# A change to a kernel

A Trainium2 kernel in raw Bass. Each change is traced through the code before it is run; then its result is given, and at the end why.

## The inputs

From the reference program:

~~~python
D_MODEL = 1024
BATCH = 1
SEQ = 256
DEPTH = 1
GRID_W = 64
N_MEM = 256
EPS = 1e-6
ATT_HEADS = 8
ATT_KV_HEADS = 2
ATT_HEAD_DIM = 64
ATT_WIDTH = ATT_HEADS * ATT_HEAD_DIM
KV_WIDTH = ATT_KV_HEADS * ATT_HEAD_DIM
ROPE_THETA = 10000.0
Q_BLOCK = 128
SGU_GROUPS = 4
SGU_WIDTH = 512
SGU_GROUP_CH = SGU_WIDTH // SGU_GROUPS
SGU_CHUNK = 128
IN_COLS = ATT_WIDTH + 2 * KV_WIDTH + 2 * SGU_WIDTH + 2 * D_MODEL
X_HEADS = 4
X_HEAD_DIM = 128
X_WIDTH = X_HEADS * X_HEAD_DIM
N_GROUPS = 4
EXPERTS_PER_GROUP = 4
N_EXPERTS = N_GROUPS * EXPERTS_PER_GROUP
TOP_K = 2
D_EXPERT = 512
DEPTH_2 = 2
N_MIXERS = 2
SB_HEADS = 16
SB_HEAD_DIM = D_MODEL // SB_HEADS
RET_HEADS = 8
RET_QK_DIM = D_MODEL // RET_HEADS
RET_V_DIM = 2 * RET_QK_DIM
RET_CHUNK = 128
ROPE_BASE = 10000.0
N_EXPERTS_2 = 16
EXPERTS_PER_GROUP_2 = N_EXPERTS_2 // N_GROUPS
D_EXPERT_2 = D_MODEL // 2
N_SB = (DEPTH_2 + 1) // 2
N_RET = DEPTH_2 // 2
DEEPNORM_ALPHA = (2 * DEPTH_2) ** 0.25
LN_EPS = 1e-5
def setup_inputs(seed=0):
    out = dict(first_inputs(seed))
    for name, value in second_inputs(seed + 1).items():
        if name != "x":
            out[name + "_2"] = value
    return out
def setup_inputs(seed=0):
    import zlib
    import numpy as np
    out = dict(_drawn_inputs(seed))
    spreads = {}
    factors = {'b_rg': 2.683, 'ret_gn_g_2': 8.0, 'router_b_2': 8.0}
    for name, (base, spread) in spreads.items():
        noise = np.random.default_rng([zlib.crc32(name.encode()), seed]).standard_normal(out[name].shape)
        drawn = base * np.exp(spread * noise) if base else spread * noise
        out[name] = __import__('jax').numpy.asarray(drawn.astype(out[name].dtype))
    for name, factor in factors.items():
        out[name] = (out[name] * factor).astype(out[name].dtype)
    return out
~~~

## The kernel

This version passes the check below. Parts that the changes do not touch are left out, as marked.

~~~python
from contextlib import ExitStack
import concourse.bass as bass
import numpy as np
from concourse import mybir
F32 = mybir.dt.float32
F32R = mybir.dt.float32r
I32 = mybir.dt.int32
U32 = mybir.dt.uint32
ALU = mybir.AluOpType
ACT = mybir.ActivationFunctionType
AX = mybir.AxisListType.X
P = 128
SEQ = 256
NT = SEQ // P
D = 1024
KC = D // P
# ... lines 17 to 26 left out
ATT_SCALE = 64.0 ** -0.5
# ... lines 28 to 68 left out
def build(nc, A, out, stop, final_ready):
    ctx = ExitStack()
    def sb(name, shape, dt=F32):
        return ctx.enter_context(nc.sbuf_tensor(name, shape, dt))
    sems = {}
    def S(name):
        if name not in sems:
            sems[name] = ctx.enter_context(nc.semaphore(name))
        return sems[name]
# ... lines 78 to 152 left out
    turn = {"A": 0, "B": 0}
    where = {}
    POOLS = {"A": [0, 1, 2, 3], "B": [4, 5, 6, 7]}
# ... lines 156 to 171 left out
        ins.then_inc(drained[where[key][0]], 1)
    def read(eng, key):
        b, k = where[key]
        eng.wait_ge(drained[b], k)
    def k8(w, c0, n=512):
        return w[:, c0:c0 + n].rearrange("(c p) n -> p c n", p=P), KC * n
    def k4(w, r0):
        return w[r0:r0 + 512, :].rearrange("(c p) n -> p c n", p=P), PAN
    ada = [A["ada_w_2"][s // 2, s % 2] for s in range(4)]
    w_in, w_ckv, sbw, rtw = A["w_in"][0], A["w_ckv"][0], A["sb_w_in_2"][0], A["ret_w_in_2"][0]
    stream = [(("ckv", j), k8(w_ckv, 512 * j)) for j in range(2)]
    IN = [("q", 0, 512), ("kv", 512, 256), ("su", 768, 512), ("sv", 1280, 512), ("ga0", 1792, 512),
# ... lines 184 to 191 stand in the diff
    stream += [(("cq", 0), k8(A["w_cq"][0], 0)), (("co", 0), k4(A["w_co"][0], 0))]
    stream += [(("moe", 0), None)]
    stream += [(("sb", j), k8(sbw, 512 * j)) for j in range(6)]
    stream += [(("sb_out", j), k4(A["sb_w_out_2"][0], 512 * j)) for j in range(2)]
    stream += [(("moe", 1), None)]
    stream += [(("ret", j), k8(rtw, 512 * j)) for j in range(12)]
    stream += [(("ret_out", j), k4(A["ret_w_out_2"][0], 512 * j)) for j in range(4)]
    stream += [(("moe", 2), None)]
    MOE_W = [(A["w_gate"][0], A["w_up"][0], A["w_down"][0])] + [
        (A["moe_w_gate_2"][i], A["moe_w_up_2"][i], A["moe_w_down_2"][i]) for i in range(2)]
    stream = [x for key, src in stream for x in [(key, src)] + ada_panels(ADA_AFTER.get(key, ()))]
    if stop:
# ... lines 204 to 256 left out
    GQT, GKT, GV = zv(10496, 4, SEQ), zv(11520, 2, SEQ), zv(12032, NT, P)
# ... lines 258 to 284 left out
    RANK = RT[:, 0:32].rearrange("p (t e) -> p t e", t=NT)
    COMB = RT[:, 32:64].rearrange("p (t e) -> p t e", t=NT)
    SELT = RT[:, 64:96].rearrange("p (t e) -> p t e", t=NT)
    RKX = RT[:, 96:98]
    B_XG, B_TR, B_GU, B_Y = 4, 5, 6, 7
    def m(L, name):
        return S(f"m{L}_{name}")
    def wait_expert(eng, L, name, v):
        v = v + L * (NE - 1 if name == "scat" else NE)
        if not isinstance(v, int) or v > 0:
            eng.wait_ge(S("expert_" + name), v)
    def wait_pair(eng, L, name, v):
# ... lines 297 to 303 stand in the diff
            return nc.tensor.matmul(o, l, r, start=start, stop=stop, skip_group_check=True)
        def transposes(key, src, chunks):
            for j in range((chunks + 1) // 2):
                o = claim(pe, (key, j), "B")
                for c in (2 * j, 2 * j + 1):
                    if c < chunks:
                        for t in range(NT):
                            at = (c % 2) * SEQ + t * P
                            ins = nc.tensor.transpose(o[:, at:at + P], src(t, c), ident)
                fill(ins, (key, j))
        def turned(key, chunks):
            for j in range((chunks + 1) // 2):
# ... lines 316 to 378 left out
            freed_by[(key, j)] = (S("out_panel_read"), op_reads[0])
        def released(key, last):
            b, k = where[last]
            freed_by[key] = (filled[b], k)
        pending = []
        def ada_columns(n, o, row, ones):
            if to_moe(n):
                r = slice(64 * (n % 2), 64 * (n % 2) + 64)
                by8 = row.rearrange("p (i c) -> p c i", c=KC)
                for c in range(KC):
                    ins = mm(o[r, c:c + 1], by8[:, c, :], ones, True, True)
            else:
# ... lines 391 to 403 stand in the diff
            o = claim(pe, ("ada", n), pool)
            for c in range(KC):
                g = 32 * (c % 4)
                ins = mm(o[g:g + 32, :], SILC[:, c, :], w[:, c, :], c < 4, c >= 4)
            fill(ins, ("ada", n))
            released(("ada", n), ("ada", n))
            pending.append(n)
# ... lines 411 to 417 stand in the diff
                pe.wait_ge(drained[b], uses[b])
            for _ in range(n):
                mm(ps[:, b, :], ident, CST[:, 0:512], True, True)
        pe.wait_ge(S("cst_in"), 16)
        pe.wait_ge(S("vec_in"), 16 * 7)
        for i in range(2):
            o = claim(pe, ("vec", i), "B")
            r = (52, 96)[i]
            fill(nc.tensor.transpose(o[:, 0:r], VROW[0:r, i, :], CST[0:r, C_ID:C_ID + r]), ("vec", i))
        mn = Z[:, 2048:4096].rearrange("p (t d) -> p t d", t=NT)
        pe.wait_ge(S("xn_ready"), 1)
        transposes("mem", lambda t, c: mn[:, t, c * P:(c + 1) * P], KC)
        keep_warm(4)
# ... lines 431 to 435 left out
        keep_warm(3)
        turned("x", KC)
        pe.wait_ge(S("ws_in"), 16)
        o = claim(pe, ("ws", 0), "B")
# ... lines 440 to 444 left out
        def attention(tag, heads, q_at, k_at, v_at, half, fillers):
            def scores(h):
                o = claim(pe, (tag, "s", h), "B")
                for t in range(NT):
                    ins = mm(o[:, t * SEQ:(t + 1) * SEQ], q_at(h)[:, t * P:(t + 1) * P], k_at(h), t == 0, t == NT - 1)
                fill(ins, (tag, "s", h))
            def turn_probs(h):
                pe.wait_ge(S(f"{tag}_probs"), h + 1)
                o = claim(pe, (tag, "p", h), "B")
                pr = prob_buf[tag][h % 2]
                for c in range(2):
                    for t in range(NT):
                        ins = nc.tensor.transpose(o[:, c * SEQ + t * P:c * SEQ + (t + 1) * P],
                                                  pr[:, t, c * P:(c + 1) * P], ident)
                fill(ins, (tag, "p", h))
            def values(h):
                read(pe, (tag, "p", h))
                o = claim(pe, (tag, "v", h), "A")
                pt = probT_buf[tag][h % 2]
                rows = slice(64 * (h % 2), 64 * (h % 2) + 64) if half else slice(0, P)
                for c in range(2):
                    ins = mm(o[rows, 0:SEQ], v_at(h, c), pt[:, c * SEQ:(c + 1) * SEQ], c == 0, c == 1)
                fill(ins, (tag, "v", h))
            scores(0)
            for h in range(heads):
                if h + 1 < heads:
                    scores(h + 1)
                if h < len(fillers):
                    ada_panel(fillers[h], "A")
                elif h == len(fillers):
                    ada_flush("A")
                turn_probs(h)
                if h >= 1:
                    values(h - 1)
            values(heads - 1)
        pe.wait_ge(S("qk_roped"), 1)
        transposes("gq", lambda t, c: QR[:, t, c * P:(c + 1) * P], 4)
        transposes("gk", lambda t, c: KD[:, t, c * P:(c + 1) * P], 2)
        turned("gq", 4)
        turned("gk", 2)
        for t in range(NT):
            read(pe, (("in", "kv"), t))
# ... lines 487 to 493 stand in the diff
            o = claim(pe, ("sgu", t), "A")
            for g in range(4):
                ins = mm(o[:, g * P:(g + 1) * P], WST[:, g, :], SV[:, t, g * P:(g + 1) * P], True, True)
            fill(ins, ("sgu", t))
        for t in range(NT):
            read(pe, ("sgu", t))
        transposes("sg", lambda t, c: SU[:, t, c * P:(c + 1) * P], 4)
        for h in range(8):
            read(pe, ("g", "v", h))
# ... lines 503 to 518 stand in the diff
            read(pe, (("cq", 0), f))
            read(pe, (("ckv", 0), f))
        for t in range(NT):
            read(pe, (("ckv", 1), t))
        attention("c", 4, lambda h: CQT[:, h, :], lambda h: MKT[:, h, :],
                  lambda h, c: MVV[:, c, h * P:(h + 1) * P], False, [6])
        for h in range(4):
# ... lines 526 to 532 stand in the diff
                o = claim(pe, ("gate", s, h), "B")
                fill(mm(o, cst(C_ONES), GB[:, h * 512:(h + 1) * 512], True, True), ("gate", s, h))
        def moe(L):
            src = XN if L == 0 else X
            wr, nr = (WR1, 20) if L == 0 else (WR2, 16)
            if L == 0:
                pe.wait_ge(S("xn_ready"), 4)
            else:
# ... lines 541 to 546 stand in the diff
                for c in range(KC):
                    ins = mm(o[:, 32 * t:32 * t + nr], hT[:, c, t * P:(t + 1) * P], wr[:, c, :], c == 0, c == KC - 1)
            fill(ins, ("route", L))
            acc = [claim(pe, ("y", L, i), "A") for i in range(4)]
            pe.wait_ge(S("acc_zero"), L + 1)
            if L:
                gate_rows(2 * L - 1)
            for i in list(range(4)) * (2 if L else 4):
                ins = mm(acc[i], YH[0][:, 0:P], YH[0], True, False)
            ins.then_inc(m(L, "xdone"), 1)
            mm(acc[3], YH[0][:, 0:P], YH[0], True, False).then_inc(m(L, "x_gu"), 1)
            pe.wait_ge(S("chosen"), L + 1)
            o = claim(pe, ("rank", L), "B")
# ... lines 560 to 629 left out
            def expert(e, i, a, first, final):
                s = [place[("moe", L), PER * a + j][0] for j in range(PER)]
                at = [place[("moe", L), PER * a + j][1] for j in range(PER)]
# ... lines 633 to 689 left out
            gather_pair()
            turn_pair(L, 1)
            pe.wait_ge(S("table"), L + 1)
            expert(0, 0, 0, True, False)
            expert(1, 0, 1, False, False)
            with pe.Fori(1, NE // 2 - 1) as i:
                for a in range(2):
                    expert(2 * i + a, i, a, False, False)
            expert(NE - 2, NE // 2 - 1, 0, False, False)
            expert(NE - 1, NE // 2 - 1, 1, False, True)
            wait_expert(pe, L, "ye", NE)
            wait_expert(pe, L, "swt", NE)
# ... lines 702 to 714 stand in the diff
            for j in range(4, 6):
                project(("sb", j))
            for j in range(4):
                for f in range(2):
                    read(pe, (("sb", j), f))
            gate_rows(0)
            def logits(tag, j, stop):
                o = [claim(pe, (tag, 2 * j + k), "B") for k in range(2)]
                rows = [slice(64 * k, 64 * k + 64) for k in range(2)]
                for k in range(2):
                    mm(o[k][:, 0:256], SKT[rows[k], j, 0:P], SQT[rows[k], j, :], True, stop)
                for k in range(2):
# ... lines 727 to 734 stand in the diff
                    read(pe, (("sb", j), t))
            def accumulate(h):
                pe.wait_ge(S("sp"), h + 1)
                o = ps[:, where[("z2", h)][0], :]
                e = SE[:, h, :]
                mm(o[:, 0:256], cst(C_NEGU), e[:, 0:256], False, False)
                mm(o[:, 256:384], cst(C_NEGU), e[:, 256:384], False, False)
                mm(o[:, 128:256], cst(C_NEG1), e[:, 256:384], False, False)
                mm(o[:, 0:128], MASK[:, 0, :], MASK[:, 1, :], False, False)
                mm(o[:, 256:384], MASK[:, 0, :], MASK[:, 1, :], False, True).then_inc(S("logit"), 1)
            def sb_values(j):
                o = []
# ... lines 747 to 749 left out
                for k, h in enumerate((2 * j, 2 * j + 1)):
                    mm(o[k][half_rows(h), 0:256], SBV[:, 0, 64 * h:64 * h + 64], SE[:, h, 0:256], True, False)
                for k, h in enumerate((2 * j, 2 * j + 1)):
                    fill(mm(o[k][half_rows(h), 128:256], SBV[:, 1, 64 * h:64 * h + 64], SE[:, h, 256:384], False, True), ("sv", h))
            pe.wait_ge(S("mask_ready"), 1)
            logits("z2", 0, False)
            for j in range(8):
                if j < 7:
                    logits("z2", j + 1, False)
                accumulate(2 * j)
                accumulate(2 * j + 1)
                if j >= 1:
                    sb_values(j - 1)
            sb_values(7)
# ... lines 764 to 781 stand in the diff
            for j in range(6, 12):
                project(("ret", j))
            turned("rq", KC)
            turned("rk", KC)
            gate_rows(2)
            for j in range(4, 8):
                for t in range(NT):
                    read(pe, (("ret", j), t))
            def ret_scores(h):
                o = claim(pe, ("rs", h), "B")
                mm(o[:, 0:256], RKT[:, h, 0:P], RQT[:, h, :], True, False)
                fill(mm(o[:, 256:384], RKT[:, h, P:SEQ], RQT[:, h, P:SEQ], False, True), ("rs", h))
# ... lines 794 to 797 left out
                mm(o[:, 0:256], s[:, 0:128], RV[:, 0, 256 * h:256 * h + 256], True, True)
                mm(o[:, 256:512], s[:, 128:256], RV[:, 0, 256 * h:256 * h + 256], True, False)
                fill(mm(o[:, 256:512], s[:, 256:384], RV[:, 1, 256 * h:256 * h + 256], False, True), ("rv", h))
            ret_scores(0)
            for h in range(8):
                if h < 7:
                    ret_scores(h + 1)
                ret_values(h)
            for h in range(8):
                read(pe, ("rv", h))
            pe.wait_ge(S("ret_gated"), 1)
            transposes("ro", lambda t, c: RG[:, t, c * P:(c + 1) * P], 16)
# ... lines 810 to 816 stand in the diff
            assert progress[0] == len(taken)
    @block.sync
    def _(sp):
        blocks_done = [None]
        def wait_expert_read(L, e, j):
            if j == 0:
                sp.wait_ge(S("table"), L + 1)
                blocks_done[0] = sp.value_load(TBL[0:1, L, 2, bass.ds(e, 1)], min_val=1, max_val=48)
            done = blocks_done[0]
            wait_expert(sp, L, "gu" if j < 2 else "y", e + 1)
            sp.wait_ge(m(L, "x_gu" if j < 2 else "xdone"), done)
        def wait_slot(key, j):
# ... lines 829 to 832 left out
            if old[0] == "moe":
# ... lines 834 to 855 left out
        for key, src in stream:
            if key == ("ckv", 1):
                sp.dma_start(X[:, :, :], A["x"][0].rearrange("(t p) d -> p t d", p=P)).then_inc(S("x_in"), 16)
            if src:
                if key in (("sb", 3), ("ret", 3)):
                    gains(0 if key[0] == "sb" else 2)
                if key == ("ret", 3):
# ... lines 863 to 889 left out
    TURN = {
        "mem": (lambda c: VT[:, 0, V_MEM + c:V_MEM + c + 1], None), "x": (lambda c: VT[:, 0, V_MIX + c:V_MIX + c + 1], None),
        "xc": (lambda c: VT[:, 0, V_CROSS + c:V_CROSS + c + 1], None),
        ("moe", 0): (lambda c: GMOE[:, c:c + 1], None),
        "ro": (lambda c: VT[:, 0, V_GN + c:V_GN + c + 1], None),
    }
    for tag, s in (("sbx", 0), (("moe", 1), 1), ("rx", 2), (("moe", 2), 3)):
        TURN[tag] = ((lambda s: lambda c: ADA[:, 24 * s + 8 + c:24 * s + 9 + c])(s), (lambda s: lambda c: ADA[:, 24 * s + c:24 * s + c + 1])(s))
    @block.scalar
    def _(act):
# ... lines 900 to 938 left out
        def turn_split(key, chunks, at=0):
            scale, shift = TURN.get(key, (None, None))
            for j in range((chunks + 1) // 2):
                o = result(act, (key, j))
                for c in (2 * j, 2 * j + 1):
                    i = o[:, (c % 2) * SEQ:(c % 2) * SEQ + SEQ]
                    if shift:
                        ins = nc.scalar.activation(high(at + c), i, ACT.Identity, scale=scale(c), bias=shift(c))
                    elif scale:
                        ins = nc.scalar.activation(high(at + c), i, Copy, scale=scale(c))
                    else:
                        ins = nc.scalar.activation(high(at + c), i, Copy)
                ins.then_inc(S("turned_hi"), 1)
# ... lines 952 to 960 left out
        turn_split("mem", KC)
# ... lines 962 to 971 left out
        turn_split("x", KC)
# ... lines 973 to 978 left out
        for t in range(NT):
            o = result(act, (("in", "kv"), t))
            nc.scalar.activation(GV[:, t, :], o[:, 128:256], Copy)
            drain(nc.scalar.activation(QK5[:, t, 512:640], o[:, 0:128], Copy), (("in", "kv"), t))
        for nme, v, after in (("su", SU, "sv"), ("sv", SV, "ga0")):
# ... lines 984 to 986 left out
        for nme, v, h, after in (("ga0", GA, 0, "ga1"), ("ga1", GA, 1, "gb0"), ("gb0", GBT, 0, "gb1"), ("gb1", GBT, 1, None)):
# ... lines 988 to 993 left out
        def ada_copy(*ns):
            for n in ns:
                move(("ada", n), AROW[:, n % 2, :])
        def attention(tag, heads, scale, fillers):
            def exps(h):
                act.wait_ge(S(f"{tag}_max"), h + 1)
                if h >= 2:
                    result(act, (tag, "p", h - 2))
                o = result(act, (tag, "s", h))
                for t in range(NT):
                    ins = nc.scalar.activation(prob_buf[tag][h % 2][:, t, :], o[:, t * SEQ:(t + 1) * SEQ], ACT.Exp,
                                               bias=SX[:, h % 2, 0, t:t + 1], scale=scale, accum_out=SX[:, h % 2, 1, t:t + 1])
                drain(ins, (tag, "s", h))
            exps(0)
            for h in range(heads):
                if h + 1 < heads:
                    exps(h + 1)
                if h < len(fillers):
                    ada_copy(fillers[h])
# ... lines 1013 to 1023 stand in the diff
        ada_copy(4, 5)
        split_next(("cq", 0))
        turn_split("xc", KC)
        for f in range(2):
            move((("cq", 0), f), halves(CQT[:, 2 * f:2 * f + 2, :]))
        attention("c", 4, X_SCALE, [6])
        split_next(("co", 0))
        ada_copy(7, 8)
        def gate_out(s):
            for h in range(2):
                move(("gate", s, h), GB[:, h * 512:(h + 1) * 512])
        def moe(L):
            if L > 0:
                act.wait_ge(S("ada_scale"), 2 * L)
            turn_out(("moe", L), KC, lambda c: hT[:, c, :])
# ... lines 1039 to 1107 left out
                        act.wait_ge(m(L, "x_y"), b1 + j)
                        act.wait_ge(m(L, "x_swt"), b1 + j)
                        yh_out(2, m(L, "x_yh"))
            pair_rows_out(1)
            act.wait_ge(S("table"), L + 1)
            expert(0, 0, 0, False)
            expert(1, 0, 1, False)
            with act.Fori(1, NE // 2 - 1) as i:
                for a in range(2):
                    expert(2 * i + a, i, a, False)
            expert(NE - 2, NE // 2 - 1, 0, False)
            expert(NE - 1, NE // 2 - 1, 1, True)
# ... lines 1120 to 1126 stand in the diff
            turn_split("sbx", KC)
            for j in range(4):
                split_next(("sb", j + 1))
                for f in range(2):
                    q = 4 * (j % 2) + 2 * f
                    move((("sb", j), f), halves((SQT if j < 2 else SKT)[:, q:q + 2, :]), scale=(ATT_SCALE if j < 2 else 1.0))
            for j in range(4, 6):
                if j == 4:
                    split_next(("sb", 5))
                for t in range(NT):
                    move((("sb", j), t), SBV[:, t, 512 * (j - 4):512 * (j - 3)])
            gate_out(0)
# ... lines 1139 to 1147 left out
                nc.scalar.activation(g, g, ACT.Ln, bias=1.0).then_inc(S("log1p"), 1)
            def values_high(h):
                o = result(act, ("sv", h))
                r = slice(64 * (h % 2), 64 * (h % 2) + 64)
                nc.scalar.activation(HTH[r, h // 2, :], o[r, 0:SEQ], Copy).then_inc(S("sv_high"), 1)
            for h in range(16):
                act.wait_ge(S("logit"), h + 1)
                move(("z2", h), SE[:, h, :], slice(0, 384), ACT.Exp)
                if h % 2 and h >= 5:
                    values_high(h - 5)
                    values_high(h - 4)
            for h in range(12, 16):
# ... lines 1160 to 1170 stand in the diff
            turn_split("rx", KC)
            for j in range(4):
                split_next(("ret", j + 1))
                for t in range(NT):
                    move((("ret", j), t), (RQRAW if j < 2 else RKRAW)[:, t, 512 * (j % 2):512 * (j % 2) + 512])
            act.wait_ge(S("ret_roped"), 1)
            for j in range(4, 6):
# ... lines 1178 to 1184 stand in the diff
                split_next(("ret", j + 1))
                for t in range(NT):
                    move((("ret", j), t), RV[:, t, 512 * (j - 4):512 * (j - 3)])
            for j in range(8, 12):
                if j < 11:
                    split_next(("ret", j + 1))
                for t in range(NT):
                    move((("ret", j), t), RG[:, t, 512 * (j - 8):512 * (j - 7)], func=ACT.Silu)
            gate_out(2)
            split_next(("ret_out", 0))
            turn_split("ro", 16)
            for j in range(1, 4):
                split_next(("ret_out", j))
            ada_copy(22, 23)
        if NLAYER > 2:
            moe(2)
    norms = []
    @block.vector
    def _(dve):
# ... lines 1204 to 1251 left out
        def turn_split(key, chunks, at=0):
            scale, shift = TURN.get(key, (None, None))
            for j in range((chunks + 1) // 2):
                turned_banks[0] += 1
                dve.wait_ge(S("turned_hi"), turned_banks[0])
                o = result(dve, (key, j))
                if shift:
                    for c in (2 * j, 2 * j + 1):
                        ins = V.tensor_scalar(hT[:, c, :], o[:, (c % 2) * SEQ:(c % 2) * SEQ + SEQ], scale(c), shift(c), ALU.mult, ALU.add)
                    link(ins)
                    both = slice(2 * j, 2 * j + 2)
                    drain(V.tensor_tensor(HTL[:, both, :], hT[:, both, :], HTH[:, both, :].bitcast(F32), ALU.subtract), (key, j))
                    continue
                for c in (2 * j, 2 * j + 1):
                    i = o[:, (c % 2) * SEQ:(c % 2) * SEQ + SEQ]
                    hi, lo = high(at + c).bitcast(F32), low(at + c)
                    if scale:
                        ins = V.scalar_tensor_tensor(out=lo, in0=i, scalar=scale(c), in1=hi, op0=ALU.mult, op1=ALU.subtract)
                    else:
                        ins = V.tensor_tensor(lo, i, hi, ALU.subtract)
                drain(ins, (key, j))
# ... lines 1273 to 1282 left out
        turn_split("mem", KC)
        dve.wait_ge(S("x_in"), 16)
        rms_to(XN, X, S("xn_ready"))
        turn_split("x", KC)
# ... lines 1287 to 1301 left out
        def ada_sum(n):
            o = result(dve, ("adac", n))
            if to_moe(n):
                r, m = slice(64 * (n % 2), 64 * (n % 2) + 64), n % 6 // 2
                at = 24 * (n // 6) + 8 * m
                drain(V.tensor_tensor(ADA[r, at:at + 8], o[r, 0:8], ADAB[r, n // 12, m, :], ALU.add), ("adac", n))
            else:
                drain(V.tensor_tensor(ADA[:, 4 * n:4 * n + 4], o[:, 0:4], VT[:, 1, 4 * n:4 * n + 4], ALU.add), ("adac", n))
            if n % 6 == 3 or n % 6 == 5:
                read(dve, ("adac", n))
                v = ADA[:, 4 * n - 4:4 * n + 4]
                V.tensor_scalar(v, v, 1.0, None, ALU.add).then_inc(S("ada_scale" if n % 6 == 3 else "ada_set"), 1)
# ... lines 1314 to 1352 left out
        def attention(tag, heads, scale, fillers, out_rows):
            def maxima(h):
                o = result(dve, (tag, "s", h))
                link(V.tensor_reduce(SX[:, h % 2, 0, :], o.rearrange("p (t k) -> p t k", t=NT), AX, ALU.max))
                V.tensor_scalar(SX[:, h % 2, 0, :], SX[:, h % 2, 0, :], -scale, None, ALU.mult).then_inc(S(f"{tag}_max"), 1)
            def normalise(h):
                read(dve, (tag, "s", h))
                link(V.reciprocal(SX[:, h % 2, 2, :], SX[:, h % 2, 1, :]))
                for t in range(NT):
                    pr = prob_buf[tag][h % 2][:, t, :]
                    ins = V.tensor_scalar(pr, pr, SX[:, h % 2, 2, t:t + 1], None, ALU.mult)
                ins.then_inc(S(f"{tag}_probs"), 1)
            def values_out(h):
                split_values((tag, "v", h), *out_rows(h))
            maxima(0)
            for h in range(heads):
                if h + 1 < heads:
                    maxima(h + 1)
                normalise(h)
                if 1 <= h <= len(fillers):
                    ada_sum(fillers[h - 1])
                if h >= 1:
                    values_out(h - 1)
            values_out(heads - 1)
            if len(fillers) >= heads:
# ... lines 1378 to 1384 stand in the diff
            for g in range(4):
                v = SU[:, t, g * P:(g + 1) * P]
                ins = V.scalar_tensor_tensor(out=v, in0=o[:, g * P:(g + 1) * P], scalar=VT[:, 0, V_BS + g:V_BS + g + 1], in1=v, op0=ALU.add, op1=ALU.mult)
            drain(ins, ("sgu", t))
        turn_split("sg", 4, 4)
        for t in range(NT):
            for h in range(2):
                read(dve, (("in", f"ga{h}"), t))
                v = GA[:, t, 512 * h:512 * h + 512]
                drain(V.tensor_tensor(v, result(dve, ("att_out", "o", t, h)), v, ALU.mult), ("att_out", "o", t, h))
        for t in range(NT):
            for h in range(2):
                read(dve, (("in", f"gb{h}"), t))
                v, g = GBT[:, t, 512 * h:512 * h + 512], GA[:, t, 512 * h:512 * h + 512]
                drain(V.tensor_tensor(v, result(dve, ("sgu_out", "o", t, h)), v, ALU.mult), ("sgu_out", "o", t, h))
# ... lines 1400 to 1408 stand in the diff
                    v = X[:, t, 512 * h:512 * h + 512]
                    drain(V.tensor_tensor(v, result(dve, keys(t, h)), v, ALU.add), keys(t, h))
            for t in range(NT):
                for h in range(2):
# ... lines 1413 to 1421 stand in the diff
            oh = RT[:, 160:192].rearrange("p (t e) -> p t e", t=NT)
            em = RT[:, 192:224].rearrange("p (t e) -> p t e", t=NT)
            link(V.tensor_tensor(oh, bc(cst(C_GRP, 16), [NT, 16], 1), gidx.broadcast_to([P, NT, 16]), ALU.is_equal))
            link(V.tensor_tensor(em, logits, oh, ALU.mult))
            link(V.tensor_scalar(oh, oh, BIG, -BIG, ALU.mult, ALU.add))
            link(V.tensor_tensor(em, em, oh, ALU.add))
            v8 = RT[:, 232:248].rearrange("p (t e) -> p t e", t=NT)
            link([V.max(v8[:, t, :], em[:, t, :]) for t in range(NT)][-1])
            link([V.max_index(RTI[:, 1, t, :], v8[:, t, :], em[:, t, :]) for t in range(NT)][-1])
            V.tensor_tensor(RT[:, 224:226], v8[:, :, 1], v8[:, :, 0], ALU.subtract).then_inc(S("pair_logits"), 1)
        def diag(s):
            dve.wait_ge(S("ada_set"), s + 1)
            V.tensor_tensor(GB[:, :].rearrange("p (c n) -> p c n", n=P), bc(ident, [KC, P], 1),
                            ADA[:, 24 * s + 16:24 * s + 24].unsqueeze(2).broadcast_to([P, KC, P]), ALU.mult).then_inc(S("diag"), 1)
# ... lines 1436 to 1449 stand in the diff
            o = result(dve, ("route", L))[:, 0:64].rearrange("p (t e) -> p t e", t=NT)[:, :, 0:nr]
            lg = RT[:, 256:256 + 2 * nr].rearrange("p (t e) -> p t e", t=NT)
            drain(V.tensor_tensor(lg, o, bc((BR1 if L == 0 else BR2)[:, :], [NT, nr], 1), ALU.add), ("route", L))
            read(dve, ("route", L))
            g8 = RT[:, 320:336].rearrange("p (t e) -> p t e", t=NT)
            gsum, gval = RT[:, 336:338], RT[:, 338:340]
            if L == 0:
                el = lg[:, :, 4:20]
                link(V.tensor_copy(pad[:, :, 0:4], lg[:, :, 0:4]))
            else:
                el = lg
                l8 = RT[:, 340:356].rearrange("p (t e) -> p t e", t=NT)
# ... lines 1462 to 1620 left out
                if t == 0:
                    link(ins)
            ins.then_inc(S("x_ready"), 1)
            dve.wait_ge(S("x_ready"), k + 1)
        if NLAYER > 0:
            moe(0)
            residual(lambda t, h: ("y", 0, 2 * t + h))
            rstd(moments(lambda t: X[:, t, :], D, EPS_RMS, True))
            dve.wait_ge(S("gains_in"), 16)
            for t in range(NT):
                v = X[:, t, :]
                ins = V.scalar_tensor_tensor(out=v, in0=v, scalar=RS[:, 0, t:t + 1], in1=LNG[:, 0, :], op0=ALU.mult, op1=ALU.mult)
# ... lines 1633 to 1643 stand in the diff
                e = SE[:, h, :]
                link(V.scalar_tensor_tensor(out=e, in0=o[:, 0:384], scalar=0.0, in1=e, op0=ALU.max, op1=ALU.add))
                d = e.rearrange("p (b q) -> p b q", b=3)[:, 0:3:2, :]
                V.tensor_tensor(d, d, bc(cst(C_CAUSAL), [2, P], 1), ALU.mult).then_inc(S("sp"), 1)
            def values_out(h):
                dve.wait_ge(S("sv_high"), h + 1)
# ... lines 1650 to 1660 stand in the diff
                    values_out(h - 5)
                    values_out(h - 4)
            for h in range(12, 16):
                values_out(h)
            deepnorm(lambda t, h: ("sb_out", "o", t, h), 0, 1)
        if NLAYER > 1:
# ... lines 1667 to 1676 stand in the diff
                    for t in range(NT):
                        read(dve, (("ret", 2 * n + j), t))
                x = raw.rearrange("p t (h d) -> p t h d", d=P)
                y = dst.rearrange("p t (h d) -> p t h d", d=P)
                for t in range(NT):
                    cos, sin = (bc(CS2[:, i, t, :], [8, 64], 1) for i in range(2))
                    x1, x2 = x[:, t, :, 0:64], x[:, t, :, 64:128]
                    a1 = RT1[:, t, :].rearrange("p (h i) -> p h i", i=64)
                    a2 = RT2[:, t, :].rearrange("p (h i) -> p h i", i=64)
                    V.tensor_tensor(a1, x1, cos, ALU.mult)
                    link(V.tensor_tensor(a2, x2, sin, ALU.mult))
                    link(V.tensor_tensor(y[:, t, :, 0:64], a1, a2, ALU.subtract))
                    V.tensor_tensor(a1, x2, cos, ALU.mult)
                    link(V.tensor_tensor(a2, x1, sin, ALU.mult))
                    ins = V.tensor_tensor(y[:, t, :, 64:128], a1, a2, ALU.add)
                    if n == 1 and t == 1:
# ... lines 1693 to 1700 stand in the diff
            dve.wait_ge(S("decay_in"), 16)
            def decayed(h):
                if h >= 2:
                    result(dve, ("rv", h - 2))
                o = result(dve, ("rs", h))
                drain(V.tensor_tensor(SM[:, h % 2, :], o[:, 0:384], DM[:, 384 * h:384 * h + 384], ALU.mult), ("rs", h))
            def stats(h):
                o = result(dve, ("rv", h))
                return moments(lambda t: o[:, 256 * t:256 * t + 256], 256, EPS_LN, False, h % 2)
            def gated(h, k):
                rstd(k)
                for j in range(8, 12):
                    for t in range(NT):
                        read(dve, (("ret", j), t))
# ... lines 1715 to 1734 left out
            turn_split("ro", 16)
            deepnorm(lambda t, h: ("ret_out", "o", t, h), 2, 3)
        if NLAYER > 2:
            moe(2)
# ... lines 1739 to 1742 left out
    def _(pool):
# ... lines 1744 to 1782 left out
        split_low(("in", "gb0"), ("in", "gb1"), ("att_out", 0), ("sgu_out", 0), ("w_out", 0), ("w_out", 1))
        norm()
        split_low(("cq", 0), ("co", 0))
# ... lines 1786 to 1788 left out
        split_low(*[("sb", j) for j in range(6)], ("sb_out", 0), ("sb_out", 1))
# ... lines 1790 to 1792 left out
        split_low(*[("ret", j) for j in range(12)])
        for h in range(8):
            norm()
        split_low(*[("ret_out", j) for j in range(4)])
# ... lines 1797 to 1800 left out
NAMES = ['x', 'mem', 'g_mix', 'w_in', 'g_q', 'g_k', 'w_att_out', 'sgu_ln_g', 'sgu_ln_b', 'w_s', 'b_s', 'w_sgu_out', 'w_out',
# ... lines 1802 to 1805 left out
FINAL = {None: 5, ('co',): 1, ('moe', 0): 1, ('sb_out',): 2, ('moe', 1): 3, ('ret_out',): 4}
# ... lines 1807 to 1810 left out
    arrays, A = {}, {}
# ... lines 1812 to 1814 left out
        A[name] = nc.dram_tensor(f"in_{name}", a.shape, mybir.dt.from_np(a.dtype), kind="ExternalInput").ap()
# ... lines 1816 to 1819 left out
~~~

## The check

Each version is built for the chip and then run in the instruction-level simulator with its race detector on. The run must end, and the outputs must be finite and agree with the reference within bounds. A version can fail by a data race, a semaphore race, a deadlock, NaN or inf, wrong values, a read of memory that it has not written, or a refusal by the build. The simulator fills memory that was never written with NaN and refuses most reads of bytes that still belong to an earlier tile.

## Change 1, to the kernel above

~~~diff
--- before.py
+++ after.py
@@ -184,8 +184,8 @@
           ("ga1", 2304, 512), ("gb0", 2816, 512), ("gb1", 3328, 512)]
     def ada_panels(ns):
         return [(("ada", n), k8(ada[n // 6], 512 * (n % 6))) for n in ns]
-    ADA_AFTER = {("in", "gb1"): (0, 1), ("sgu_out", 0): (2, 3), ("w_out", 1): (4, 5), ("cq", 0): (6,), ("co", 0): (7, 8), ("moe", 0): (9, 10),
-                 ("sb", 5): (11, 12, 13), ("sb_out", 1): (14, 15), ("moe", 1): (16, 17, 18, 19), ("ret", 5): (20, 21), ("ret_out", 3): (22, 23)}
+    ADA_AFTER = {("in", "gb1"): (0,), ("sgu_out", 0): (1, 2, 3), ("w_out", 1): (4, 5), ("cq", 0): (6,), ("co", 0): (7, 8), ("moe", 0): (9, 10, 11),
+                 ("sb", 5): (12, 13, 14, 15), ("sb_out", 1): (16, 17), ("moe", 1): (18, 19, 20, 21), ("ret_out", 3): (22, 23)}
     stream += [(("in", n), k8(w_in, c0, w)) for n, c0, w in IN]
     stream += [(("att_out", 0), k4(A["w_att_out"][0], 0)), (("sgu_out", 0), k4(A["w_sgu_out"][0], 0))]
     stream += [(("w_out", j), k4(A["w_out"][0], 512 * j)) for j in range(2)]
@@ -297,7 +297,7 @@
         eng.wait_ge(S("pair_" + name), v + L * (NE // 2 if name == "sel" else NE))
     block = ctx.enter_context(nc.Block())
     NLAYER = sum(1 for k in order if k[0] == "moe")
-    MOE_ADA = [(9, 10), (16, 17, 18, 19)]
+    MOE_ADA = [(9, 10, 11), (18, 19, 20, 21)]
     @block.tensor
     def _(pe):
         def mm(o, l, r, start, stop):
@@ -391,13 +391,13 @@
                 for f in range(4):
                     ins = mm(o[:, f:f + 1], row[:, f * P:(f + 1) * P], ones, True, True)
             fill(ins, ("adac", n))
-        def ada_flush(pool="B"):
-            if pending:
-                n = pending.pop()
+        def ada_flush(pool="B", left=0):
+            while len(pending) > left:
+                n = pending.pop(0)
                 read(pe, ("ada", n))
                 ada_columns(n, claim(pe, ("adac", n), pool), AROW[:, n % 2, :], cst(C_PICK, 1))
         def ada_panel(n, pool="B"):
-            ada_flush(pool)
+            ada_flush(pool, 1)
             w = panel(pe, ("ada", n), 512)
             if n == 0:
                 pe.wait_ge(S("silu_c"), 1)
@@ -411,7 +411,6 @@
         def ada_panels_now(*ns):
             for n in ns:
                 ada_panel(n)
-            ada_flush()
         def keep_warm(n):
             b = POOLS["B"][turn["B"] % 4]
             if uses[b]:
@@ -487,7 +486,7 @@
         def half_rows(h):
             return slice(64 * (h % 2), 64 * (h % 2) + 64)
         attention("g", 8, lambda h: GQT[half_rows(h), h // 2, :], lambda h: GKT[half_rows(h), h // 4, :],
-                  lambda h, c: GV[:, c, 64 * (h // 4):64 * (h // 4) + 64], True, [0, 1])
+                  lambda h, c: GV[:, c, 64 * (h // 4):64 * (h // 4) + 64], True, [0])
         read(pe, ("ws", 0))
         for t in range(NT):
             pe.wait_ge(S("sv_normed"), t + 1)
@@ -503,16 +502,17 @@
         out_project("att_out", 1)
         turned("sg", 4)
         out_project("sgu_out", 1, 4)
-        ada_panels_now(2, 3)
+        ada_panels_now(1, 2, 3)
         pe.wait_ge(S("merged"), 4)
         transposes("mg", lambda t, c: GA[:, t, c * P:(c + 1) * P], KC)
+        ada_flush()
         turned("mg", KC)
         out_project("w_out", 2)
         ada_panels_now(4, 5)
-        keep_warm(2)
+        keep_warm(4)
         pe.wait_ge(S("xn_ready"), 3)
         transposes("xc", lambda t, c: XN[:, t, c * P:(c + 1) * P], KC)
-        keep_warm(2)
+        ada_flush()
         turned("xc", KC)
         project_T(("cq", 0))
         for f in range(2):
@@ -526,7 +526,7 @@
             read(pe, ("c", "v", h))
         out_project("co", 1)
         ada_panels_now(7, 8)
-        keep_warm(2)
+        keep_warm(4)
         def gate_rows(s):
             pe.wait_ge(S("diag"), s + 1)
             for h in range(2):
@@ -541,6 +541,7 @@
                 pe.wait_ge(S("x_ready"), 2 * L)
             by8 = src[:, :, :].rearrange("p t (i c) -> p t c i", c=KC)
             transposes(("moe", L), lambda t, c: by8[:, t, c, :], KC)
+            ada_flush()
             turned(("moe", L), KC)
             o = claim(pe, ("route", L), "B")
             for t in range(NT):
@@ -702,13 +703,14 @@
             scatter(1, True)
             if L < 2:
                 ada_panels_now(*MOE_ADA[L])
-                keep_warm((2, 8)[L])
+                keep_warm((2, 6)[L])
         if NLAYER > 0:
             moe(0)
         if ("sb", 0) in order:
             pe.wait_ge(S("x_ready"), 1)
             transposes("sbx", lambda t, c: X[:, t, c * P:(c + 1) * P], KC)
-            keep_warm(4)
+            ada_flush()
+            keep_warm(2)
             turned("sbx", KC)
             for j in range(4):
                 project_T(("sb", j))
@@ -727,8 +729,8 @@
                     fill(mm(o[k][:, 256:384], SKT[rows[k], j, P:SEQ], SQT[rows[k], j, P:SEQ], False, stop), (tag, 2 * j + k))
             for j in range(8):
                 logits("z1", j, True)
-                if j in (1, 3, 5):
-                    ada_panel(11 + j // 2, "A")
+                if j % 2:
+                    ada_panel(12 + j // 2, "A")
             ada_flush("A")
             for j in range(4, 6):
                 for t in range(NT):
@@ -764,18 +766,18 @@
             for h in range(16):
                 read(pe, ("sv", h))
             out_project("sb_out", 2)
-            ada_panels_now(14, 15)
-            keep_warm(10)
+            ada_panels_now(16, 17)
+            keep_warm(12)
         if NLAYER > 1:
             moe(1)
         if ("ret", 0) in order:
             pe.wait_ge(S("x_ready"), 3)
             transposes("rx", lambda t, c: X[:, t, c * P:(c + 1) * P], KC)
-            keep_warm(4)
+            ada_flush()
+            keep_warm(2)
             turned("rx", KC)
             for j in range(6):
                 project(("ret", j))
-            ada_panels_now(20, 21)
             pe.wait_ge(S("ret_roped"), 1)
             transposes("rq", lambda t, c: RQ[:, t, c * P:(c + 1) * P], KC)
             transposes("rk", lambda t, c: RK[:, t, c * P:(c + 1) * P], KC)
@@ -810,7 +812,7 @@
             turned("ro", 16)
             out_project("ret_out", 4)
             ada_panels_now(22, 23)
-            keep_warm(8)
+            keep_warm(10)
         if NLAYER > 2:
             moe(2)
         if stop is None:
@@ -1013,11 +1015,11 @@
                 if h >= 2:
                     result(act, (tag, "v", h - 2))
                 move((tag, "p", h), probT_buf[tag][h % 2])
-        attention("g", 8, ATT_SCALE, [0, 1])
+        attention("g", 8, ATT_SCALE, [0])
         split_next(("att_out", 0))
         turn_split("sg", 4, 4)
         split_next(("sgu_out", 0))
-        ada_copy(2, 3)
+        ada_copy(1, 2, 3)
         split_next(("w_out", 0))
         turn_split("mg", KC)
         split_next(("w_out", 1))
@@ -1120,7 +1122,7 @@
         if NLAYER > 0:
             moe(0)
         if ("sb", 0) in order:
-            ada_copy(9, 10)
+            ada_copy(9, 10, 11)
             act.wait_ge(S("ada_scale"), 1)
             result(act, ("y", 0, 3))
             split_next(("sb", 0))
@@ -1160,11 +1162,11 @@
                 values_high(h)
             split_next(("sb_out", 0))
             split_next(("sb_out", 1))
-            ada_copy(14, 15)
+            ada_copy(16, 17)
         if NLAYER > 1:
             moe(1)
         if ("ret", 0) in order:
-            ada_copy(16, 17, 18, 19)
+            ada_copy(18, 19, 20, 21)
             act.wait_ge(S("ada_scale"), 3)
             result(act, ("y", 1, 3))
             split_next(("ret", 0))
@@ -1178,7 +1180,6 @@
                 split_next(("ret", j + 1))
                 for t in range(NT):
                     move((("ret", j), t), RV[:, t, 512 * (j - 4):512 * (j - 3)])
-            ada_copy(20, 21)
             turn_out("rq", KC, lambda c: RQT[:, c, :])
             turn_out("rk", KC, lambda c: RKT[:, c, :])
             for j in range(6, 8):
@@ -1378,7 +1379,7 @@
                 ada_sum(fillers[heads - 1])
         def half_rows(h):
             return slice(64 * (h % 2), 64 * (h % 2) + 64)
-        attention("g", 8, ATT_SCALE, [0, 1], lambda h: (half_rows(h), h // 2))
+        attention("g", 8, ATT_SCALE, [0], lambda h: (half_rows(h), h // 2))
         for t in range(NT):
             read(dve, (("in", "su"), t))
             o = result(dve, ("sgu", t))
@@ -1400,9 +1401,10 @@
                 read(dve, ("sgu_out", "o", t, h))
                 read(dve, ("att_out", "o", t, h))
                 V.tensor_tensor(g, g, v, ALU.add).then_inc(S("merged"), 1)
+        ada_sum(1)
+        turn_split("mg", KC)
         ada_sum(2)
         ada_sum(3)
-        turn_split("mg", KC)
         def residual(keys):
             for t in range(NT):
                 for h in range(2):
@@ -1413,9 +1415,9 @@
                     read(dve, keys(t, h))
         residual(lambda t, h: ("w_out", "o", t, h))
         rms_to(XN, X, S("xn_ready"))
+        turn_split("xc", KC)
         ada_sum(4)
         ada_sum(5)
-        turn_split("xc", KC)
         attention("c", 4, X_SCALE, [6], lambda h: (slice(0, P), h))
         residual(lambda t, h: ("co", "o", t, h))
         def top_two(L, logits, gidx):
@@ -1436,14 +1438,14 @@
         def moe(L):
             if L == 0:
                 rms_to(XN, X, S("xn_ready"))
-            for n in ((7, 8), (14, 15), (22, 23))[L]:
-                ada_sum(n)
             if L:
                 dve.wait_ge(S("ada_scale"), 2 * L)
             V.memset(YH[0].bitcast(F32), 0.0).then_inc(S("acc_zero"), 1)
             pad = RT[:, 304:320].rearrange("p (t e) -> p t e", t=NT)
             V.memset(pad, -BIG)
             turn_out(("moe", L), KC, lambda c: hT[:, c, :])
+            for n in ((7, 8), (16, 17), (22, 23))[L]:
+                ada_sum(n)
             if L > 0:
                 diag(2 * L - 1)
             nr = 20 if L == 0 else 16
@@ -1633,11 +1635,12 @@
             ins.then_inc(S("x_ready"), 1)
             dve.wait_ge(S("x_ready"), 1)
         if ("sb", 0) in order:
+            dve.wait_ge(S("ada_scale"), 1)
             ada_sum(9)
+            turn_split("sbx", KC)
             ada_sum(10)
+            ada_sum(11)
             diag(0)
-            dve.wait_ge(S("ada_scale"), 1)
-            turn_split("sbx", KC)
             def weights(h):
                 dve.wait_ge(S("log1p"), h // 4 + 1)
                 o = result(dve, ("z2", h))
@@ -1650,11 +1653,12 @@
                 o = result(dve, ("sv", h))
                 r = half_rows(h)
                 drain(V.tensor_tensor(HTL[r, h // 2, :], o[r, 0:SEQ], HTH[r, h // 2, :].bitcast(F32), ALU.subtract), ("sv", h))
-            for n in (11, 12, 13):
+            for n in range(12, 16):
                 o = result(dve, ("ada", n))
                 drain(V.tensor_copy(AROW[:, n % 2, :], o), ("ada", n))
-            for n in (11, 12, 13):
-                ada_sum(n)
+                if n > 12:
+                    ada_sum(n - 1)
+            ada_sum(15)
             for h in range(16):
                 weights(h)
                 if h % 2 and h >= 5:
@@ -1667,10 +1671,12 @@
             moe(1)
             deepnorm(lambda t, h: ("y", 1, 2 * t + h), 1, 2)
         if ("ret", 0) in order:
-            for n in range(16, 20):
-                ada_sum(n)
             dve.wait_ge(S("ada_scale"), 3)
+            ada_sum(18)
+            ada_sum(19)
             turn_split("rx", KC)
+            ada_sum(20)
+            ada_sum(21)
             dve.wait_ge(S("cos_sin"), 1)
             for n, (raw, dst) in enumerate(((RQRAW, RQ), (RKRAW, RK))):
                 for j in range(2):
@@ -1693,8 +1699,6 @@
                         ins.then_inc(S("ret_roped"), 1)
                     else:
                         link(ins)
-            ada_sum(20)
-            ada_sum(21)
             turn_out("rq", KC, lambda c: RQT[:, c, :])
             turn_out("rk", KC, lambda c: RKT[:, c, :])
             diag(2)
~~~

### Trace

1. Hunks in order.
- ADA_AFTER: stream position of the ada weight panels.
- MOE_ADA: (9,10,11) and (18..21).
- `ada_flush(pool, left)` pops from the front of `pending`; `ada_panel` flushes down to one; `ada_panels_now` no longer flushes. Buffers: AROW[:, n % 2], pool B or A banks.
- PE gqa filler [0]; PE panels 1,2,3, with flushes after the mg, xc, moe, sbx and rx transposes; keep_warm counts.
- z1 loop: panels 12..15 at odd j, pool A. Then 16,17; 20,21 dropped in ret.
- ACT: `ada_copy` lists follow.
- DVE: `ada_sum` order changed around mg, xc, moe, sbx, rx; the copy loop covers 12..15; diag(0) comes after turn_split("sbx").

2. Does the panel stream still match PE consumption (`assert progress[0] == len(taken)`)? Stream: gb1, 0, att_out, sgu_out, 1,2,3, w_out×2, 4,5, cq, 6, co, 7,8, moe0, 9,10,11, sb0-5, 12-15, sb_out×2, 16,17, moe1, 18-21, ret0-11, ret_out×4, 22,23. PE takes 0 in the g attention; 1,2,3 after sgu_out; 4,5 after w_out; 6 in the c attention; 7,8 after co; 9-11 at the end of moe(0); 12-15 after project(("sb",5)); 16,17; 18-21 at the end of moe(1); 22,23. Same order, each of 24 once. Placement code is left out.

3. Can AROW, with two slots, be overwritten before its columns are read? `ada_flush(pool, 1)` precedes each panel. Panels 1,2,3: pending [] gives ada1; [1] gives ada2; [1,2] flushes adac1, then ada3; pending is [2,3]. So adac(n-2) is always issued before ada n. The copier waits for ada n to be filled, and the Trainium skill's TensorE page states that matmuls start and complete in program order, so slot n % 2 has been read by then. Middle trip, 18-21: ada18, ada19, adac18, ada20, adac19, ada21. Across bursts the explicit flushes leave pending empty (2,3 after mg, 4,5 after xc, 10,11 after sbx). The order holds throughout.

4. Does the g attention with [0] close? h=0: ada0 in A; ACT copies it at h=0. h=1: `ada_flush("A")` gives adac0 before turn_probs(1). DVE at h=1 runs ada_sum(0) before values_out(0), and PE issues adac0 before values(0). No cycle. Filler [6] has the same shape, with pending empty because 4,5 were flushed.

5. Bank rotation around mg, four B banks counted from y. ada1 y, ada2 y+1, adac1 y+2, ada3 y+3, mg0 y, mg1 y+1, mg2 y+2, mg3 y+3, adac2 y, adac3 y+1. mg2 needs adac1 drained: DVE has `ada_sum(1)` before `turn_split("mg", KC)`. mg0, mg1 and mg3 need ACT copies, and `ada_copy(1, 2, 3)` precedes ACT's turn_split. adac2 needs mg0 drained by turn_split, and ada_sum(2) comes after it. Every wait points backward.

6. xc: ada4 z, ada5 z+1, xc0..xc3 on z+2, z+3, z, z+1, then adac4 and adac5 on z+2, z+3. ACT copies 4,5 before turn_split; DVE sums after turn_split. keep_warm(4) waits on bank z+2's prior use, which does not depend on these sums.

7. moe(L): transposes, flush of two, `turned`. DVE runs turn_out, then the two sums, then diag(2L-1). adac7 takes the bank of the first transpose, drained in turn_out by an engine that waits for no sum 7. Does `dve.wait_ge(S("ada_scale"), 2 * L)` now sit before a needed sum? Scale increments come from n=3,9,15,21. moe(1) needs 2: ada_sum(9) ran in the sb block. moe(2) needs 4: ada_sum(21) ran in ret. ada_set comes from n=5,11,17,23: diag(1) needs 2 (n=11, done), diag(2) needs 3 (n=17, in moe(1)), diag(3) needs 4 (n=23, on the line just before it). All met.

8. Moving the sums also removes a DVE wait on adac8 ahead of `V.memset(YH[0]...)` and the pad memset. At L=0 DVE has already gone through residual over all of co, so the co matmuls have completed; what can be in flight includes ada 7,8 and keep_warm, which read SILC, panels and CST, and the moe(0) transposes and adac7, which read XN, AROW and CST. At L=1 and 2 deepnorm over sb_out or ret_out plays that part. YH's allocation is left out, and the printed lines show no shared reader.

9. sbx: ada9 x, ada10 x+1, adac9 x+2, ada11 x+3; keep_warm(2) waits for ada9 on x, which ACT copies. Transposes take x..x+3; x+2 needs adac9 drained, and `ada_sum(9)` stands before turn_split("sbx"). x+1 and x+3 need copies 10 and 11, made before ACT's turn_split. adac10 and adac11 go to x, x+1 and are summed afterwards. diag(0) needs ada_set 1, long met, and gate_rows(0) waits for diag 1. sbx reads ADA columns of s=0 only.

10. z1: A banks from a. j=1: ada12 a. j=3: ada13 a+1. j=5: adac12 a+2, ada14 a+3. j=7: adac13 a, ada15 a+1. Flush: adac14 a+2, adac15 a+3. DVE: copy 12, copy 13, sum 12, copy 14, sum 13, copy 15, sum 14, sum 15. adac13 on a needs copy 12; ada15 on a+1 needs copy 13; adac14 needs sum 12; adac15 on a+3 needs copy 14. Each precedes on DVE the item that waits for it. Could z1 banks hold DVE up in a circle? The printed DVE lines read z2, not z1; the ACT lines for z1 are left out.

11. rx: ada18 x, ada19 x+1, adac18 x+2, ada20 x+3, adac19 x, ada21 x+1, then keep_warm(6) on x+2 waits for adac18's drain. Question: can DVE reach ada_sum(18)? It needs moe(1)'s y results, filled by the scatter issued before these panels, then deepnorm, then ada_scale 3, given by ada_sum(15). It gets there; the warm matmuls only start late. rx0 on x+2 needs sum 18, rx2 on x needs sum 19, both before turn_split("rx"). rx1 and rx3 need ACT copies 20, 21, made before its turn_split. adac20 and adac21 on x+2, x+3 follow the drains of rx0 and rx1; sums 20, 21 come after turn_split.

12. Values: does each +1.0 cover finished columns? `v = ADA[:, 4 * n - 4:4 * n + 4]` needs n-1 and n. Pairs 2/3, 4/5, 8/9, 10/11, 14/15, 16/17, 20/21, 22/23 are summed in order. The rx turn reads n=12..15, moe(2) reads 18..21. turned_hi order (mg, xc, sbx, rx, ro) is the same on ACT and DVE.

13. Weighing: no fault is found. The riskiest new accesses are ACT's copy of ada 20 into AROW slot 0 and the claim of x+2 for rx; `ada_flush(pool, 1)` closes the first and `ada_sum(18)` before turn_split closes the second. Residual doubt lies in the unprinted panel placement, moe's direct use of banks 4 to 7, and YH's location. The forecast is that the version passes.

Verdict before the run: it passes the check (chance of passing: 85 in 100).

### Result

The version passed the check.

## Why change 1 passed

A near version deadlocked:

~~~text
DeadlockException: Deadlock detected!
simulate(): machine quiescent with 37 timeline(s) still parked — deadlock:
  core 0 I-1040: parked on SemWait { wait: SyncWait { sync_type: semaphore, id: 114, ant_name: Some("drained6"), wait_mode: sem_ge_imm, wait_value: Some(9), wait_reg: None }, receive_overhead_ns: 29 }
  core 0 I-12549: parked on SemWait { wait: SyncWait { sync_type: semaphore, id: 210, ant_name: Some("hi_split"), wait_mode: sem_ge_imm, wait_value: Some(53), wait_reg: None }, receive_overhead_ns: 35 }
[cut]
~~~

From that version to this one:

~~~diff
--- before.py
+++ after.py
@@ -1402,7 +1402,8 @@
                 read(dve, ("att_out", "o", t, h))
                 V.tensor_tensor(g, g, v, ALU.add).then_inc(S("merged"), 1)
+        ada_sum(1)
         turn_split("mg", KC)
-        for n in range(1, 4):
-            ada_sum(n)
+        ada_sum(2)
+        ada_sum(3)
         def residual(keys):
             for t in range(NT):
@@ -1636,7 +1637,8 @@
         if ("sb", 0) in order:
             dve.wait_ge(S("ada_scale"), 1)
+            ada_sum(9)
             turn_split("sbx", KC)
-            for n in range(9, 12):
-                ada_sum(n)
+            ada_sum(10)
+            ada_sum(11)
             diag(0)
             def weights(h):
@@ -1671,7 +1673,9 @@
         if ("ret", 0) in order:
             dve.wait_ge(S("ada_scale"), 3)
+            ada_sum(18)
+            ada_sum(19)
             turn_split("rx", KC)
-            for n in range(18, 22):
-                ada_sum(n)
+            ada_sum(20)
+            ada_sum(21)
             dve.wait_ge(S("cos_sin"), 1)
             for n, (raw, dst) in enumerate(((RQRAW, RQ), (RKRAW, RK))):
~~~

The place nearest to failure was the reuse of pool B's four banks. With `ada_flush(pool, 1)`, PE's claims for `ada_panels_now(1, 2, 3)` are ada1 y, ada2 y+1, adac1 y+2, ada3 y+3; mg0 to mg3 then take y to y+3. So mg2 needs adac1 drained, which only `ada_sum(1)` does. It now stands before `turn_split("mg", KC)`, which itself needs all four mg banks.

In the near version `turn_split("mg", KC)` came first: DVE waited for mg2, and PE's claim of mg2 waited for adac1's drain. `drained6` >= 9 is likely that claim, with y = bank 4; the message names neither engine nor tile. The `hi_split` >= 53 wait is likely downstream.

The same circle threatened sbx2, which takes adac9's bank, and rx, where `keep_warm(6)` and rx0 need adac18 and rx2 needs adac19. Sums 9, 18 and 19 now precede those turns. These two circles were not run separately.

The later sums can follow their turns, since their columns are claimed after the transposes.

The deciding rule is that a claim waits for its bank's previous drain, so that drain may not sit behind work needing the new fill. The body of `claim` is left out; `keep_warm` prints the same kind of wait, `pe.wait_ge(drained[b], uses[b])`, and the near version's deadlock on `drained6` agrees with it.

On a chip. No chip run of this version is shown, and a pass in the simulator leaves that open.

The trace in hindsight. The forecast was right. Step 5 decided it: mg2 falls on adac1's bank, and `ada_sum(1)` precedes the turn. Steps 9 and 11 found the same dependence at sbx and rx; their bank counts recount correctly, as do step 10's pool A rotation and step 7's `ada_scale` and `ada_set` counts. 

Step 2's panel placement, step 8's YH sharing and step 10's ACT lines for z1 rested on left-out lines. The pass settles these doubts for the simulator run only. Step 13 singled out x+2 at rx, while the near message likely shows the mg2 claim, the first such place in program order.

To carry over. When a change defers a PSUM result on a rotating bank pool, count the claims forward and check that the old tile's drain comes, on its engine, before any work needing the bank's next fill.
